# A change to a kernel

A Trainium2 kernel in Tile. Each change is traced through the code before it is run; then its result is given, and at the end why.

## The inputs

From the reference program:

~~~python
D_MODEL = 1024
BATCH = 1
SEQ = 2048
DEPTH = 1
DEC_BATCH = 1
DEC_SEQ = 64
PAST_LEN = 128
CHUNK = 64
Q_BLOCK = 128
A_HEADS = 4
A_QK_DIM = 64
A_V_DIM = 2 * A_QK_DIM
B_HEADS = 8
B_DIM = 64
A_WIDTH = A_HEADS * A_V_DIM
B_WIDTH = B_HEADS * B_DIM
MIX_WIDTH = A_WIDTH + B_WIDTH
ROT_DIM = A_QK_DIM // 4
ROPE_THETA = 500000.0
EPS = 1e-6
A_QK_WIDTH = A_HEADS * 2 * A_QK_DIM
IN_WIDTH = 2 * A_QK_WIDTH + 2 * A_WIDTH + 4 * B_WIDTH + B_HEADS
FORGET_BIAS = 3.0
kernel_name = "hybrid_diff_fox_stream_step"
F32 = jnp.float32
_first_inputs = setup_inputs
~~~

The reference program's inputs, by name, type and shape:

~~~text
x_prompt: float32 [1, 2048, 1024]
x_sample: float32 [1, 64, 1024]
cache_a_k: float32 [1, 1, 128, 4, 2, 64]
cache_a_v: float32 [1, 1, 128, 4, 128]
cache_b_k: float32 [1, 1, 128, 8, 64]
cache_b_v: float32 [1, 1, 128, 8, 64]
cache_b_logf: float32 [1, 1, 128, 8]
c_prompt: float32 [1, 1024]
c_sample: float32 [1, 1024]
norm_g: float32 [1, 1024]
w_ada: float32 [1, 1024, 3072]
b_ada: float32 [1, 3072]
w_in: float32 [1, 1024, 4104]
b_f: float32 [1, 8]
qn_a: float32 [1, 64]
kn_a: float32 [1, 64]
lam_q1: float32 [1, 64]
lam_k1: float32 [1, 64]
lam_q2: float32 [1, 64]
lam_k2: float32 [1, 64]
subln_g: float32 [1, 128]
qn_b: float32 [1, 64]
kn_b: float32 [1, 64]
w_out: float32 [1, 1024, 1024]
~~~

## The kernel

This version passes the check below. Parts that the changes do not touch are left out, as marked.

~~~python
from contextlib import ExitStack
import numpy as np
import concourse.bass as bass
import concourse.bass_isa as bass_isa
import concourse.tile as tile
from concourse import mybir
from concourse._compat import with_exitstack
F32 = mybir.dt.float32
F16 = mybir.dt.float16
BF16 = mybir.dt.bfloat16
I32 = mybir.dt.int32
AF = mybir.ActivationFunctionType
ALU = mybir.AluOpType
AX = mybir.AxisListType.X
PSUM = bass.MemoryType.PSUM
DRAM = bass.MemoryType.DRAM
D = 1024
KC = 8
# ... lines 19 to 26 left out
class Plan:
# ... lines 28 to 39 left out
    class Op:
        __slots__ = ("eng", "calls", "pos", "dur", "acc", "tiles", "preds", "succs", "npred", "rt", "start", "end", "idx", "hw", "prio", "first", "kind", "new", "dma", "block")
    class Eng:
        def __init__(self, plan, name, real):
            self._p, self._n, self._r = plan, name, real
# ... lines 45 to 48 left out
    def __init__(self, nc):
        self.ops, self.pos, self.tiles = [], -1e6, {}
        self.tags = {}
        self.pe, self.act, self.dve, self.pool, self.sp = (
            Plan.Eng(self, n, e) for n, e in zip(Plan.ENGINES, (nc.tensor, nc.scalar, nc.vector, nc.gpsimd, nc.sync)))
        self._mask = {}
        self.fresh, self.first, self.name = True, False, "start"
# ... lines 56 to 61 left out
        self.tiles[t.tensor.name] = info
        return t
    def event(self, pos, first=False, name="start"):
        self.pos, self.fresh, self.first, self.name = pos, True, first, name
    def access(self, ap):
# ... lines 67 to 69 left out
        if info["space"] == bass.MemoryType.DRAM:
            key = (tuple(ap.ap), ap.offset, "d")
            m = self._mask.get(key)
            if m is None:
                offs = [ap.offset]
                for st_, c in list(ap.ap)[:-1]:
                    offs = [o + st_ * i for o in offs for i in (range(c) if st_ else (0,))]
                st_, c = list(ap.ap)[-1]
# ... lines 78 to 86 left out
        dims = list(ap.ap)
        key = (tuple(dims), ap.offset, size)
        got = self._mask.get(key)
        if got is None:
            pst, pn = dims[0]
            p0, off = divmod(ap.offset, pst)
# ... lines 93 to 120 left out
    def record(self, eng, fn, method, a, kw):
# ... lines 122 to 140 left out
        else:
            o = Plan.Op()
            o.eng, o.calls, o.pos, o.dur, o.acc, o.idx, o.hw = eng, [], self.pos, 0.0, [], len(ops), 0.0
            o.first, o.kind = self.first, self.name + " " + eng + " d" * ("dma" in method)
# ... lines 145 to 149 left out
            o.hw, o.dur = dur
            o.block = "transpose" in method
        else:
            o.dur += dur
        o.acc += acc
    @staticmethod
    def run(ap):
        n = 1
        for s, c in reversed(list(ap.ap)[0 if bass.MemoryType.DRAM in str(ap.space) else 1:]):
            if s != n:
                break
            n *= c
        return n
    @staticmethod
    def count(ap):
        n = 1
        for _, c in list(ap.ap)[1:]:
            n *= c
        return n
    def cost(self, eng, method, a, kw, aw, ar):
# ... lines 170 to 176 stand in the diff
                return 625.0, 112.0 * n / 128 * list(ar[0].ap)[0][1] / 128
            ap, out = list(aw[0].ap), aw[0]
            src = ar[0]
            tot = 1
            for _, c in ap:
                tot *= c
            size = 4 if "32" in str(out.dtype) else 2
            row = size * min(self.run(x) for x in (out, src))
            return 450.0, tot * size / 360.0 * max(1.0, 512.0 / max(row, 64))
        if eng == "ACT":
            x = sum(93 for k in ("scale", "bias", "accum_out") if self.is_ap(kw.get(k)))
            if "Ln" in str(kw["func"]):
                x += 2560
            return 0.833 * n + (50 if psum(ar[0]) else 93) + x
        sc = sum(1 for k in ("scalar", "scalar1", "scalar2", "scale") if self.is_ap(kw.get(k)))
        if eng == "DVE":
            f32 = all("32" in str(x.dtype) and not psum(x) for x in aw[:1] + ar[:1])
            if method in ("tensor_scalar", "tensor_copy") and f32 and "accum_out" not in kw:
                return 66 + 0.521 * n + 62 * sc
# ... lines 196 to 207 left out
    def link(self):
        for o in self.ops:
# ... lines 210 to 223 left out
            for t in o.tiles:
                if t["seq"] is None:
                    seq = self.tags[t["tag"]][1]
                    t["seq"], t["first"] = len(seq), o
# ... lines 228 to 344 left out
    def prioritize(self, actual=False):
        t, at = 0.0, []
# ... lines 347 to 353 left out
        for (space, tag), (bufs, tiles) in self.tags.items():
            for a, b in zip(tiles, tiles[bufs:]):
                reuse[id(a)] = b["first"]
        for o in reversed(self.ops):
            if o.eng != "PE":
# ... lines 359 to 366 left out
                o.prio = -1e9 if o.first else d + self.SHIFT.get(o.kind, 0.0)
# ... lines 368 to 372 left out
def hybrid_layer_kernel(ctx: ExitStack, tc: tile.TileContext, x_prompt, x_sample, cache_a_k, cache_a_v,
# ... lines 374 to 378 left out
    plan = Plan(nc)
    pe, act, dve, pool, sp = plan.pe, plan.act, plan.dve, plan.pool, plan.sp
# ... lines 381 to 396 left out
    sb = ctx.enter_context(tc.tile_pool(name="sb", bufs=1))
    ps = ctx.enter_context(tc.tile_pool(name="ps", bufs=1, space=PSUM))
    dr = ctx.enter_context(tc.tile_pool(name="dr", bufs=1, space=DRAM))
    def st(shape, dt, name, tag=None, bufs=None):
        return plan.tile(sb, "SB", shape, dt, name, tag or name, bufs or 1)
    def S_tile(name):
        return plan.tile(ps, bass.MemoryType.PSUM, [128, 1024], F32, name, "S", 2)
    def Q_tile(name):
        return plan.tile(ps, bass.MemoryType.PSUM, [128, 512], F32, name, "qkv", 3)
    def O_tile(name):
        return plan.tile(ps, bass.MemoryType.PSUM, [128, 512], F32, name, "po", 1)
    hT_d = [plan.tile(dr, bass.MemoryType.DRAM, [128, 16, 256], F16, f"hTd{j}", f"hTd{j}", 1) for j in range(NB)]
    og_d = [plan.tile(dr, bass.MemoryType.DRAM, [256 if j < NB else TS, D], F32, f"ogd{j}", f"ogd{j}", 1) for j in range(NSL)]
    mod_d = plan.tile(dr, bass.MemoryType.DRAM, [2, 2, D], F32, "mod_d", "mod_d", 1)
    gate_d = plan.tile(dr, bass.MemoryType.DRAM, [2, D], F32, "gate_d", "gate_d", 1)
    nck_d = plan.tile(dr, bass.MemoryType.DRAM, [8, T], F32, "nck_d", "nck_d", 1)
    ncks_d = plan.tile(dr, bass.MemoryType.DRAM, [8, PAST + TS], F32, "ncks_d", "ncks_d", 1)
    def sigma(bound, name, tag=None, bufs=1, floor=True):
# ... lines 415 to 419 left out
        dve.tensor_scalar(out=s[:, 0:1], in0=e, scalar1=-1, scalar2=268 << 23, op0=ALU.mult, op1=ALU.add)
        dve.tensor_scalar(out=s[:, 1:2], in0=e, scalar1=14 << 23, scalar2=None, op0=ALU.subtract)
        return s.bitcast(F32)
    ring = [st([128, 2, WW], F16, f"wc{i}") for i in range(17)]
    free = list(range(17))
# ... lines 425 to 428 left out
    def w_load(g, k):
# ... lines 430 to 432 left out
        rows = w_in[k * 128:(k + 1) * 128, :]
        if g < 4:
            sp.dma_start(out=t[:, WF:WW].rearrange("p (s c) -> p s c", s=4),
                         in_=rows[:, 0:2048].rearrange("p (s c) -> p s c", s=4)[:, :, g * 128:(g + 1) * 128])
        else:
            p = g - 4
            sp.dma_start(out=t[:, WF:WF + 384].rearrange("p (s c) -> p s c", s=3),
                         in_=rows[:, 2048:3584].rearrange("p (s c) -> p s c", s=3)[:, :, p * 128:(p + 1) * 128])
            sp.dma_start(out=t[:, WF + 384:WW], in_=rows[:, 3592 + p * 128:3592 + (p + 1) * 128])
    f_box = []
    def f_load():
        f_box.append(st([128, KC, WF], F32, "fcols", tag="rt", bufs=1))
        sp.dma_start(out=f_box[0], in_=w_in[:, 3584:3592].rearrange("(k p) f -> p k f", p=128))
    def f_copy():
        for k in range(KC):
# ... lines 448 to 451 left out
    def w_max(g, k):
        if k == 0:
            wmx[g] = st([128, KC], F32, f"wmx{g}", tag="wmx", bufs=2)
        dve.tensor_reduce(out=wmx[g][:, k:k + 1], in_=rawv(g, k), axis=AX, op=ALU.max, apply_absolute_value=True)
    def w_sigma(g):
        m = st([128, 2], F32, f"wm1_{g}", tag="wm1", bufs=2)
        dve.tensor_reduce(out=m[:, 0:1], in_=wmx[g], axis=AX, op=ALU.max)
# ... lines 459 to 465 left out
    def w_unscale(g):
        u, s = usc[g], wsig[g]
        dve.tensor_scalar(out=u[:, 1:2], in0=s[:, 1:2], scalar1=sig_h[:, 1:2], scalar2=None, op0=ALU.mult)
        dve.tensor_scalar(out=u[:, 2:3], in0=u[:, 1:2], scalar1=0.5, scalar2=None, op0=ALU.mult)
        dve.tensor_scalar(out=u[:, 3:4], in0=s[:, 0:1], scalar1=sig_h[:, 0:1], scalar2=float(2.0 ** -25),
                          op0=ALU.mult, op1=ALU.mult)
    def w_coef(g):
        u = usc[g]
        if g < 4:
# ... lines 475 to 478 left out
            pool.tensor_scalar(out=sgw[g], in0=subg, scalar1=u[:, 5:6], scalar2=0.0, op0=ALU.mult, op1=ALU.add)
# ... lines 480 to 482 left out
    def w_split(g, k):
# ... lines 484 to 488 left out
        if g == 0:
            act.activation(out=hi, in_=src, func=AF.Copy, scale=usc[g][:, 0:1])
            dve.scalar_tensor_tensor(out=lo, in0=src, scalar=usc[g][:, 0:1], in1=hi, op0=ALU.mult, op1=ALU.subtract)
        else:
            pool.tensor_scalar(out=src, in0=src, scalar1=usc[g][:, 0:1], scalar2=0.0, op0=ALU.mult, op1=ALU.add)
            act.activation(out=hi, in_=src, func=AF.Copy)
            pool.tensor_tensor(out=lo, in0=src, in1=hi, op=ALU.subtract)
        free.append(raw.pop((g, k)))
    def w_free(g):
        for k in range(KC):
            free.append(next(i for i in range(17) if ring[i] is wsp[g, k]))
            del wsp[g, k]
    plan.event(-100, True)
    for k in range(W_FIRST):
        w_load(0, k)
    cc = st([128, 2, KC], F32, "cc")
    sp.dma_start(out=cc[:, 0, :], in_=c_prompt[0].rearrange("(p k) -> p k", k=KC))
    sp.dma_start(out=cc[:, 1, :], in_=c_sample[0].rearrange("(p k) -> p k", k=KC))
    wada_v = w_ada.rearrange("(p k) n -> p k n", k=KC)
    ADA_TAGS = (("PB", 2),) * 2 + (("E", 3),) * 3 + (("PT", 3),) * 3
    ada_w = {}
    def load_ada(n):
        tag, bufs = ADA_TAGS[n]
        hf, k = n // 4, 2 * (n % 4)
        t = ada_w[n] = st([128, 2, 2, 512], F32, f"wada{n}", tag=tag, bufs=bufs)
        for i in range(2):
            sp.dma_start(out=t[:, i], in_=wada_v[:, k + i, 0:2 * D].rearrange("p (s c) -> p s c", s=2)[:, :, hf * 512:hf * 512 + 512])
    bada = st([1, 2 * D], F32, "bada", tag="hT", bufs=2)
    sp.dma_start(out=bada, in_=b_ada[0:1, 0:2 * D])
    ident = st([128, 128], F32, "ident")
# ... lines 519 to 521 left out
    ones = st([1, 8], F32, "ones")
    dve.memset(ones, 1.0)
# ... lines 524 to 529 left out
    grow = st([128, 512], F32, "grow", tag="qd", bufs=1)
    cst = st([128, 3 * 128], F32, "cst", tag="u", bufs=2)
    sp.dma_start(out=cst, in_=consts[:, 0:384])
    for hf in range(2):
        sp.dma_start(out=grow[64 * hf + 32:64 * hf + 34, :], in_=norm_g[0:1, hf * 512:hf * 512 + 512].partition_broadcast(2))
    dve.tensor_copy(ident, cst[:, 0:128])
# ... lines 536 to 541 left out
        sp.dma_start(out=subg, in_=subln_g[0:1, :].partition_broadcast(128))
        sp.dma_start(out=bf_b, in_=b_f[0:1, :].partition_broadcast(128))
        dve.tensor_copy(mask_b16, cst[:, 128:384].rearrange("p (a b) -> p a b", a=2))
        dve.tensor_copy(maskS, cst[0:64, 256:320])
    cth = st([128, 2, KC], F32, "cth")
    cs = st([128, KC, 2], F32, "cs")
    act.activation(out=cth, in_=cc, func=AF.Tanh, scale=0.5)
    dve.scalar_tensor_tensor(out=cth, in0=cth, scalar=1.0, in1=cc, op0=ALU.add, op1=ALU.mult)
    dve.tensor_scalar(out=cs.rearrange("p k i -> p i k"), in0=cth, scalar1=0.5, scalar2=None, op0=ALU.mult)
# ... lines 551 to 557 left out
    def make_coefs():
        sqk = {}
        for i in range(4):
            b = st([128, 1], F32, f"gb{i}")
            dve.tensor_reduce(out=b, in_=g4[:, i, :], axis=AX, op=ALU.max, apply_absolute_value=True)
            dve.tensor_scalar(out=b, in0=b, scalar1=12.0, scalar2=None, op0=ALU.mult)
            sqk[i] = sigma(b, f"sg{i}")
        for b in range(2):
            sq, sk = sqk[2 * b], sqk[2 * b + 1]
            gt = st([128, 4, 64], F32, f"gain{b}")
            dve.tensor_scalar(out=gt[:, 0:2, :], in0=g4[:, 2 * b:2 * b + 1, :].broadcast_to([128, 2, 64]),
                              scalar1=sq[:, 0:1], scalar2=None, op0=ALU.mult)
            dve.tensor_copy(gt[:, 2:4, :], g4[:, 2 * b + 1:2 * b + 2, :].broadcast_to([128, 2, 64]))
            gain[b] = gt
            cf = st([128, 4], F32, f"cf{b}")
            dve.tensor_scalar(out=cf[:, 1:2], in0=sq[:, 1:2], scalar1=-0.125, scalar2=None, op0=ALU.mult)
            dve.tensor_scalar(out=cf[:, 0:1], in0=cf[:, 1:2], scalar1=sk[:, 1:2], scalar2=None, op0=ALU.mult)
            dve.tensor_scalar(out=cf[:, 3:4], in0=sq[:, 0:1], scalar1=-8.0, scalar2=None, op0=ALU.mult)
            dve.tensor_scalar(out=cf[:, 2:3], in0=cf[:, 3:4], scalar1=sk[:, 0:1], scalar2=None, op0=ALU.mult)
            nalpha[b], nalphaS[b], ninva[b], ninvaS[b] = cf[:, 0:1], cf[:, 1:2], cf[:, 2:3], cf[:, 3:4]
            sigk[b] = sk[:, 0:1]
        for i in range(2):
            dve.tensor_tensor_reduce(out=lt, in0=lamv[:, 2 * i, :], in1=lamv[:, 2 * i + 1, :], scale=1.0, scalar=0.0,
                                     op0=ALU.mult, op1=ALU.add, accum_out=lam[:, i:i + 1])
        act.activation(out=lam[:, 0:2], in_=lam[:, 0:2], func=AF.Exp)
        dve.tensor_scalar(out=lam[:, 2:3], in0=lam[:, 0:1], scalar1=lam[:, 1:2], scalar2=float(LAM_INIT),
                          op0=ALU.subtract, op1=ALU.add)
        dve.memset(lams[:, 0:1], 1.0)
        dve.tensor_scalar(out=lams[:, 1:2], in0=lam[:, 2:3], scalar1=-1.0, scalar2=None, op0=ALU.mult)
        dve.tensor_tensor(out=lam[:, 3:4], in0=lam[:, 2:3], in1=lams[:, 1:2], op=ALU.max)
        dve.tensor_scalar(out=lam[:, 3:4], in0=lam[:, 3:4], scalar1=1.0, scalar2=1.0 / P14, op0=ALU.add, op1=ALU.mult)
        dve.reciprocal(out=lam[:, 4:5], in_=ilamc)
        dve.tensor_scalar(out=lamc, in0=lams, scalar1=lam[:, 4:5], scalar2=None, op0=ALU.mult)
        dve.tensor_scalar(out=subg, in0=subg, scalar1=float(1.0 - LAM_INIT), scalar2=None, op0=ALU.mult)
        dve.tensor_scalar(out=subgS, in0=subg[0:64], scalar1=0.5, scalar2=None, op0=ALU.mult)
    mod_ps = {}
    WARM0, WARM1 = 9, 10
    modr = st([128, 512], F32, "modr", tag="sq", bufs=1)
    gsP = st([128, D], F32, "gsP", tag="nk", bufs=5)
    gsS = st([64, D], F32, "gsS", tag="nk", bufs=5)
# ... lines 598 to 625 stand in the diff
            sp.dma_start(out=mod_d[:, s, hf * 512:hf * 512 + 512], in_=modr[c:c + 2, :])
    def mod_load(i):
        for s in range(2):
            t = ((shP, gsP), (shS, gsS))[i][s]
            sp.dma_start(out=t, in_=mod_d[i:i + 1, s, :].partition_broadcast(128 - 64 * i))
    def warm(n):
        for _ in range(n):
            pe.matmul(mod_ps["w"], ident_b, ident_b.unsqueeze(1).broadcast_to([128, 4, 128]), start=True, stop=True)
    def gate_load(k):
        if k == 0:
            mod_ps["b"] = st([1, D], F32, "badag", tag="xh", bufs=2)
            sp.dma_start(out=mod_ps["b"], in_=b_ada[0:1, 2 * D:3 * D])
        ada_w["g", k] = st([128, D], F32, f"wadag{k}", tag="nk", bufs=5)
        sp.dma_start(out=ada_w["g", k], in_=wada_v[:, k, 2 * D:3 * D])
    def gate_mm(k):
        if k == 0:
            mod_ps["g"] = Q_tile("gatep")
        for c in range(4):
            p, cols = mod_ps["g"][32 * c:32 * c + 2, 0:256], slice(c * 256, c * 256 + 256)
            pe.matmul(p, cs[:, k, :], ada_w["g", k][:, cols], start=(k == 0), stop=False)
            if k == KC - 1:
                pe.matmul(p, ones[0:1, 0:2], mod_ps["b"][0:1, cols], start=False, stop=True)
    def gate_out():
        r = st([128, 256], F32, "gaterow", tag="skq", bufs=1)
        for c in range(4):
            a = slice(32 * c, 32 * c + 2)
            act.activation(out=r[a, :], in_=mod_ps["g"][a, 0:256], func=AF.Copy)
            sp.dma_start(out=gate_d[:, c * 256:c * 256 + 256], in_=r[a, :])
    x_t, hT = {}, {}
    XE = 1
    hTs = st([128, 16, 64], F16, "hTs")
    def x_load(j, t):
        P = 128 if j < NB else TS
        if 0 < j <= XE:
            if t == 0:
                x_t[j] = st([128, 2, D], F32, f"x{j}", tag="E", bufs=3)
            x_t[j, t] = x_t[j][:, t, :]
        else:
            x_t[j, t] = st([128, D], F32, f"x{j}_{t}", tag="xh", bufs=2)
        src = xp[(2 * j + t) * 128:(2 * j + t + 1) * 128, :] if j < NB else xs
        sp.dma_start(out=x_t[j, t][0:P, :], in_=src)
    hrs, hhl = {}, {}
    def h_stat(j, t):
        P = 128 if j < NB else TS
        junk = st([128, D], F32, f"junk{j}_{t}", tag="nk", bufs=5)
        r = st([128, 2], F32, f"hr{j}_{t}", tag="hr", bufs=4)
        x = x_t[j, t][0:P, :]
        act.activation(out=junk[0:P, :], in_=x, func=AF.Square, accum_out=r[0:P, 0:1])
# ... lines 674 to 696 stand in the diff
        gs, sh = (gsP, shP) if j < NB else (gsS, shS)
        dve.scalar_tensor_tensor(out=x, in0=x, scalar=hrs[j, t][0:P, 1:2], in1=gs[0:P, :], op0=ALU.mult, op1=ALU.mult)
        dve.tensor_tensor(out=x, in0=x, in1=sh[0:P, :], op=ALU.add)
    def h_split(j, t):
        P = 128 if j < NB else TS
        x = x_t[j, t][0:P, :].rearrange("p (k c) -> p k c", c=128)
        hl = st([128, KC, 2, 128], F16, f"hl{j}_{t}", tag="PB", bufs=2)
        act.activation(out=hl[0:P, :, 0, :], in_=x, func=AF.Copy, scale=sig_h[0:P, 0:1])
        dve.scalar_tensor_tensor(out=hl[0:P, :, 1, :], in0=x, scalar=sig_h[0:P, 0:1], in1=hl[0:P, :, 0, :], op0=ALU.mult, op1=ALU.subtract)
        hhl[j, t] = hl
    def h_trans(j, t):
        if j < NB:
            if t == 0:
                hT[0, j] = st([128, 16, 256], F16, f"hT0_{j}", tag="hT", bufs=2)
            sp.dma_start_transpose(out=hT[0, j][:, :, t * 128:(t + 1) * 128],
                                   in_=hhl.pop((j, t)).rearrange("p k a b -> p (k a b)"))
            if t == 1:
                h_store(j)
        else:
            sp.dma_start_transpose(out=hTs, in_=hhl.pop((j, t))[0:TS].rearrange("p k a b -> p (k a b)"))
    def h_store(j):
        for a in range(0, 16, 8):
            sp.dma_start(out=hT_d[j][:, a:a + 8, :], in_=hT[0, j][:, a:a + 8, :])
    def h_load(g, j):
        hT[g, j] = st([128, 16, 256], F16, f"hT{g}_{j}", tag="hT", bufs=2)
        sp.dma_start(out=hT[g, j], in_=hT_d[j])
# ... lines 723 to 729 stand in the diff
    for n in range(8):
        load_ada(n)
        if n in (3, 5):
            x_load(0, (n - 3) // 2)
    plan.event(-100, name="first w")
    f_copy()
    for k in range(KC):
        w_max(0, k)
    w_sigma(0)
    for k in range(KC):
        w_split(0, k)
# ... lines 741 to 746 stand in the diff
            mod_mm(hf, k)
            if 8 * hf + k >= WARM0:
                plan.event(-95.5 + 8 * hf + k)
# ... lines 750 to 757 stand in the diff
        warm(3)
    plan.event(-79, name="second x")
    mod_load(0)
    for j in range(1, XE + 1):
        for t in range(2):
# ... lines 763 to 778 stand in the diff
    ropeP = st([128, NT, 2, 16], F32, "ropeP")
    sp.dma_start(out=ropeP, in_=rope.rearrange("(t p) a b -> p t a b", p=128))
    ropeS = st([64, 1, 2, 16], F32, "ropeS")
    sp.dma_start(out=ropeS, in_=rope[PAST:PAST + TS].unsqueeze(1))
    load_small()
    make_coefs()
    w_coef(0)
    mod_load(1)
    lf = st([128, NT + 1, 8], F32, "lf")
    dve.memset(lf[:, NT, :], 0.0)
    qk_ps, z_ps, g1_t, u_t, n_t = {}, {}, {}, {}, {}
    qT, KT, VT, qd_t, kd_t, rs_t = {}, {}, {}, {}, {}, {}
    def inp(g, j, t, k0, k1):
        if k0 == 0:
            qk_ps[g, j, t] = Q_tile(f"q{g}_{j}_{t}")
            if g == 0 and j == 0 and t == 0:
                qk_ps["f"] = Q_tile("qf")
        p = qk_ps[g, j, t]
        for k in range(k0, k1):
            w = wsp[g, k]
            hi, lo = w[:, 0, WF:WW], w[:, 1, WF:WW]
            if j < NB:
                h, c = hT[g, j], slice(t * 128, t * 128 + 128)
# ... lines 802 to 804 left out
                if g == 0:
                    pe.matmul(f_cols(2 * j + t), h0, w[:, :, 0:WF], start=(k == 0), stop=False)
                    pe.matmul(f_cols(2 * j + t)[:, 0, :], h1, w[:, 0, 0:WF], start=False, stop=(k == KC - 1))
                pe.matmul(p, h1, hi, start=False, stop=(k == KC - 1))
            else:
                h = hTs[:, 2 * k:2 * k + 2, :].rearrange("p a b -> p (a b)")
                pe.matmul(p, h, hi, start=(k == 0), stop=(k == KC - 1))
# ... lines 812 to 814 left out
                if g == 0:
                    pe.matmul(f_cols(2 * j), h, w[:, :, 0:WF], start=(k == 0), stop=(k == KC - 1))
    def f_cols(i):
        return qk_ps["f"][:, i * 2 * WF:(i + 1) * 2 * WF].rearrange("p (a f) -> p a f", f=WF)
    def f_evac():
        s = usc[0]
        p = qk_ps["f"][:, 0:NT * 2 * WF].rearrange("p (t a f) -> p t a f", a=2, f=WF)
        act.activation(out=lf[:, 0:NT, :], in_=p[:, :, 1, :], func=AF.Copy, scale=s[:, 1:2])
        dve.scalar_tensor_tensor(out=lf[:, 0:NT, :], in0=p[:, :, 0, :], scalar=s[:, 1:2], in1=lf[:, 0:NT, :], op0=ALU.mult, op1=ALU.add)
        p = f_cols(NT)
        m = st([64, 3, WF], F32, "lowf")
        act.activation(out=m[:, 0:2, :], in_=p[64:128], func=AF.Copy, scale=s[64:128, 1:2])
        act.activation(out=m[:, 2, :], in_=p[0:64, 1, :], func=AF.Copy, scale=s[0:64, 1:2])
        dve.scalar_tensor_tensor(out=lf[0:64, NT, :], in0=p[0:64, 0, :], scalar=s[0:64, 1:2], in1=m[:, 0, :], op0=ALU.mult, op1=ALU.add)
        for i in (1, 2):
            dve.tensor_tensor(out=lf[0:64, NT, :], in0=lf[0:64, NT, :], in1=m[:, i, :], op=ALU.add)
    def u_tile(g, j):
        return st([128, 2, 384], F32, f"u{g}_{j}", tag="xh" if (g > 1 or g == 1 and j >= 6) and j % 2 else "u", bufs=2)
    def q_evac(g, j, t):
# ... lines 834 to 836 left out
        act.activation(out=u[:, t, :], in_=qk_ps[g, j, t][:, 0:384], func=AF.Copy, scale=s)
    def z_post(g, j, t):
# ... lines 839 to 842 left out
        act.activation(out=w, in_=z, func=AF.Tanh, scale=usc[g][:, 2:3])
        dve.scalar_tensor_tensor(out=w, in0=w, scalar=1.0, in1=z, op0=ALU.add, op1=ALU.mult)
        qk_ps.pop((g, j, t))
        if t == 1 and g < 4:
            pool.tensor_tensor(out=g1_t[g, j], in0=g1_t[g, j], in1=sgw[g].unsqueeze(1).broadcast_to([128, 2, 128]), op=ALU.mult)
    def q_evac_s(g):
        u = u_t[g, NB] = u_tile(g, NB)
        m = st([64, 512], F32, f"lowr{g}", tag="sq", bufs=1)
        p, s = qk_ps.pop((g, NB, 0)), usc[g]
        act.activation(out=m, in_=p[64:128, :], func=AF.Copy, scale=s[64:128, 1:2])
        for t, a, b in ((0, 0, 384), (1, 384, 512)):
            dve.scalar_tensor_tensor(out=u[0:64, t, 0:b - a], in0=p[0:64, a:b], scalar=s[0:64, 1:2], in1=m[:, a:b], op0=ALU.mult, op1=ALU.add)
    def z_post_s(g):
# ... lines 856 to 858 left out
        act.activation(out=w, in_=z, func=AF.Tanh, scale=0.5)
        dve.scalar_tensor_tensor(out=w, in0=w, scalar=1.0, in1=z, op0=ALU.add, op1=ALU.mult)
# ... lines 861 to 864 left out
    def out_rows(ap, g, j):
        c = slice((g % 4) * 128, (g % 4) * 128 + 128)
# ... lines 867 to 869 left out
    def ep_square(g, j):
        P, nt = dims(j)
        u = u_t[g, j]
        sp.dma_start(out=out_rows(ovs[g // 4, int(j == NB)], g, j), in_=u[0:P, 0:nt, 256:384])
        sq = st([128, 2, 256], F32, f"sq{g}_{j}", tag="sq", bufs=1)
        act.activation(out=sq[0:P, 0:nt, :], in_=u[0:P, 0:nt, 0:256], func=AF.Square)
        r = rs_t[g, j] = st([128, 8], F32, f"rs{g}_{j}", tag="rs", bufs=2)
        dve.tensor_reduce(out=r[0:P, 0:4 * nt], in_=sq[0:P, 0:nt, :].rearrange("p t (a d) -> p (t a) d", d=64), axis=AX, op=ALU.add)
    def ep_rstd(g, j):
# ... lines 879 to 881 left out
        pool.tensor_scalar(out=rr, in0=rr, scalar1=1.0 / 64, scalar2=EPS, op0=ALU.mult, op1=ALU.add)
        pool.tensor_tensor(out=rr, in0=rr, in1=mhalf[0:P, 0:4 * nt], op=ALU.pow)
    def ep_v(g, j):
        u = u_t[g, j]
        hf, b0 = (2 * j) // 8, (2 * j) % 8
        if b0 == 0:
            VT[g, hf] = st([128, 8, 2, 128], F16, f"VT{g}_{hf}", tag="VT", bufs=3)
        v = VT[g, hf]
        sv = usc[g][:, 3:4]
        if g < 4:
            src = u[:, :, 256:384]
            hi, lo = v[:, b0:b0 + 2, 0, :], v[:, b0:b0 + 2, 1, :]
            act.activation(out=hi, in_=src, func=AF.Copy, scale=sv)
            dve.scalar_tensor_tensor(out=lo, in0=src, scalar=sv, in1=hi, op0=ALU.mult, op1=ALU.subtract)
        else:
            for s in range(2):
                src = u[:, :, 256 + s * 64:256 + (s + 1) * 64]
                hi, lo = v[:, b0:b0 + 2, s, 0:64], v[:, b0:b0 + 2, s, 64:128]
                act.activation(out=hi, in_=src, func=AF.Copy, scale=sv)
                dve.scalar_tensor_tensor(out=lo, in0=src, scalar=sv, in1=hi, op0=ALU.mult, op1=ALU.subtract)
    def ep_apply(g, j):
# ... lines 903 to 906 left out
        rb = r[0:P, 0:4 * nt].rearrange("p (t a) -> p t a", t=nt).unsqueeze(3).broadcast_to([P, nt, 4, 64])
        dve.tensor_tensor(out=n, in0=n, in1=rb, op=ALU.mult)
    def ep_gain(g, j):
# ... lines 910 to 912 left out
        gb = gain[g // 4][0:P].rearrange("p a d -> p (a d)").unsqueeze(1).broadcast_to([P, nt, 256])
        pool.tensor_tensor(out=n, in0=n, in1=gb, op=ALU.mult)
        if g < 4:
            tb = ropeP[:, 2 * j:2 * j + 2] if j < NB else ropeS
            t1 = st([128, 2, 2, 4, 16], F32, f"rt{g}_{j}", tag="rt", bufs=1)
            for t in range(nt):
                x = u[0:P, t, 0:256].rearrange("p (a d) -> p a d", d=64)
                a, b = t1[0:P, 0, t], t1[0:P, 1, t]
                bc = lambda ap: ap.unsqueeze(1).broadcast_to([P, 4, ap.shape[-1]])
# ... lines 922 to 924 left out
                pool.tensor_tensor(out=x[:, :, 0:16], in0=a, in1=b, op=ALU.add)
    def ep_kout(g, j):
        P, nt = dims(j)
        sp.dma_start(out=out_rows(oks[g // 4, int(j == NB)], g, j), in_=u_t[g, j][0:P, 0:nt, 128:256])
    def ep_hi(g, j):
        u = u_t[g, j]
        qd = st([128, 2, 2, 2, 2, 64], F16, f"qd{g}_{j}", tag="qd", bufs=1)
        kd = st([128, 2, 2, 2, 64], F16, f"kd{g}_{j}", tag="kd", bufs=1)
        qd_t[g, j], kd_t[g, j] = qd, kd
        for t in range(2):
            q = u[:, t, 0:128].rearrange("p (a d) -> p a d", d=64).unsqueeze(2).broadcast_to([128, 2, 2, 64])
            act.activation(out=qd[:, t, :, 0], in_=q, func=AF.Copy)
        k = u[:, :, 128:256].rearrange("p t (a d) -> p t a d", d=64)
        act.activation(out=kd[:, :, :, 0, :], in_=k, func=AF.Copy, scale=sigk[g // 4])
    def ep_lo(g, j):
        u, qd, kd = u_t[g, j], qd_t[g, j], kd_t[g, j]
        for t in range(2):
            q = u[:, t, 0:128].rearrange("p (a d) -> p a d", d=64).unsqueeze(2).broadcast_to([128, 2, 2, 64])
            pool.tensor_tensor(out=qd[:, t, :, 1], in0=q, in1=qd[:, t, :, 0], op=ALU.subtract)
            k = u[:, t, 128:256].rearrange("p (a d) -> p a d", d=64)
            dve.scalar_tensor_tensor(out=kd[:, t, :, 1, :], in0=k, scalar=sigk[g // 4], in1=kd[:, t, :, 0, :],
                                     op0=ALU.mult, op1=ALU.subtract)
    def ep_trans(g, j):
        hf, b0 = (2 * j) // 8, (2 * j) % 8
        if b0 == 0:
            KT[g, hf] = st([128, 8, 2, 128], F16, f"KT{g}_{hf}", tag="KT", bufs=3)
        sp.dma_start_transpose(out=KT[g, hf][:, b0:b0 + 2].rearrange("p b s t -> p (b s) t"),
                               in_=kd_t.pop((g, j)).rearrange("p t s h d -> p (t s h d)"))
        q = st([128, 8, 128], F16, f"qT{g}_{j}", tag="qT", bufs=2)
        sp.dma_start_transpose(out=q, in_=qd_t.pop((g, j)).rearrange("p t s h w d -> p (t s h w d)"))
# ... lines 955 to 965 left out
    def qk_chunk(g, j, t, s, ci):
        i = 2 * j + t
        c0, w = chunks(i)[ci]
        Sp = S_tile(f"S{g}_{i}_{s}_{ci}")
# ... lines 970 to 972 left out
        for hl in range(2):
            for p0, pw in pieces:
                pe.matmul(Sp[:, p0:p0 + pw], qT[g, j][:, t * 4 + s * 2 + hl, :],
                          kt[:, p0 // 128:(p0 + pw) // 128, s, :], start=(hl == 0), stop=(hl == 1))
                if last and hl == 0 and p0 + pw == w:
                    m0 = 64 if g < 4 else 0
                    pe.matmul(Sp[:, w - 128 + m0:w], ident_b, mask_b16[:, g // 4, m0:128], start=False, stop=False)
        if ci == 0:
            E_t[g, i, s] = st([128, 2048], F32, f"E{g}_{i}_{s}", tag="E", bufs=3)
# ... lines 982 to 985 left out
        E, sm = E_t[g, i, s], st_t[g, i, s]
        m = sm[:, 2 * s + ci:2 * s + ci + 1]
        init = 3e38 if ci == 0 else sm[:, 2 * s:2 * s + 1]
        if g < 4:
            dve.tensor_scalar(out=E[:, c0:c0 + w], in0=Sp[:, 0:w], scalar1=nalpha[0], scalar2=init,
                              op0=ALU.mult, op1=ALU.min, accum_out=m)
        else:
            dve.tensor_tensor_reduce(out=E[:, c0:c0 + w], in0=Sp[:, 0:w], in1=nk_t[g, s, ci][:, 0:w], scale=nalpha[1],
                                     scalar=init, op0=ALU.add, op1=ALU.min, accum_out=m)
    def row_exp(g, i, s):
        L = (i + 1) * 128
        E, sm = E_t[g, i, s], st_t[g, i, s]
        n = 2 * s + len(chunks(i)) - 1
        act.activation(out=E[:, 0:L], in_=E[:, 0:L], func=AF.Exp, scale=-1.0, bias=sm[:, n:n + 1],
                       accum_out=sm[:, 4 + s:5 + s])
    def PB_new(g, i, s):
        PB_t[g, i, s] = st([128, 16, 2, 128], F16, f"PB{g}_{i}_{s}", tag="PB", bufs=2)
# ... lines 1003 to 1014 left out
    def row_hi_B(g, i, s):
        nb = i + 1
        E, sm, PB = E_t[g, i, s], st_t[g, i, s], PB_new(g, i, s)
        if on_pool(i, s):
            pool.tensor_scalar(out=E[:, 0:nb * 128], in0=E[:, 0:nb * 128], scalar1=sm[:, 6:7], scalar2=0.0, op0=ALU.mult, op1=ALU.add)
            act.activation(out=PB[:, 0:nb, 0, :], in_=E[:, 0:nb * 128].rearrange("p (b c) -> p b c", c=128), func=AF.Copy)
            return
        act.activation(out=PB[:, 0:nb, 0, :], in_=E[:, 0:nb * 128].rearrange("p (b c) -> p b c", c=128), func=AF.Copy,
                       scale=sm[:, 6:7])
    def row_lo_B(g, i, s):
        nb = i + 1
        E, sm, PB = E_t.pop((g, i, s)), st_t.pop((g, i, s)), PB_t[g, i, s]
        if on_pool(i, s):
            pool.tensor_tensor(out=PB[:, 0:nb, 1, :], in0=E[:, 0:nb * 128].rearrange("p (b c) -> p b c", c=128), in1=PB[:, 0:nb, 0, :], op=ALU.subtract)
            return
        dve.scalar_tensor_tensor(out=PB[:, 0:nb, 1, :], in0=E[:, 0:nb * 128].rearrange("p (b c) -> p b c", c=128),
                                 scalar=sm[:, 6:7], in1=PB[:, 0:nb, 0, :], op0=ALU.mult, op1=ALU.subtract)
    def row_t_A(g, i):
        L = (i + 1) * 128
        act.activation(out=E_t[g, i, 1][:, 0:L], in_=E_t[g, i, 1][:, 0:L], func=AF.Copy, scale=st_t[g, i, 0][:, 7:8])
    def row_a_A(g, i):
        L = (i + 1) * 128
        E1, E2 = E_t.pop((g, i, 0)), E_t[g, i, 1]
        dve.scalar_tensor_tensor(out=E2[:, 0:L], in0=E1[:, 0:L], scalar=st_t[g, i, 0][:, 6:7], in1=E2[:, 0:L],
                                 op0=ALU.mult, op1=ALU.add)
    def row_hi_A(g, i):
        nb = i + 1
        act.activation(out=PB_new(g, i, 0)[:, 0:nb, 0, :], in_=E_t[g, i, 1][:, 0:nb * 128].rearrange("p (b c) -> p b c", c=128),
                       func=AF.Copy)
    def row_lo_A(g, i):
        nb = i + 1
        E2, PB = E_t.pop((g, i, 1)), PB_t[g, i, 0]
        pool.tensor_tensor(out=PB[:, 0:nb, 1, :], in0=E2[:, 0:nb * 128].rearrange("p (b c) -> p b c", c=128),
                          in1=PB[:, 0:nb, 0, :], op=ALU.subtract)
    def row_trans(g, i, s):
        nb = i + 1
        PB = PB_t.pop((g, i, s))
        PT_t[g, i, s] = st([128, 32, 128], F16, f"PT{g}_{i}_{s}", tag="PT", bufs=3)
        for b0 in range(0, nb, 8):
            b1 = min(nb, b0 + 8)
            sp.dma_start_transpose(out=PT_t[g, i, s][:, 2 * b0:2 * b1, :], in_=PB[:, b0:b1].rearrange("p b h c -> p (b h c)"))
    o_ps, og_t, or_t = {}, {}, {}
    def pv(g, i, s, part, n):
        if part == 0 and s == 0:
            o_ps[g, i] = O_tile(f"o{g}_{i}")
# ... lines 1060 to 1072 left out
    def og_dst(g, j):
        c = slice(g * 128, g * 128 + 128)
# ... lines 1075 to 1080 left out
        sp.dma_start(out=og_dst(g, j), in_=og_t.pop((g, j))[0:P, 0:nt, :])
    def outA_sq(g, i, j, t):
# ... lines 1083 to 1086 left out
        kw = dict(scale=usc[g][0:P, 4:5]) if j < NB else {}
        act.activation(out=og_t[g, j][0:P, t, :], in_=o_ps[g, i][0:P, 0:128], func=AF.Square, accum_out=r[0:P, :], **kw)
        pool.tensor_scalar(out=r[0:P], in0=r[0:P], scalar1=1.0 / 128, scalar2=EPS, op0=ALU.mult, op1=ALU.add)
# ... lines 1090 to 1097 left out
    def outB(g, i, j, t):
# ... lines 1099 to 1103 left out
        act.activation(out=w2, in_=o[:, :, 1, :], func=AF.Copy)
        dve.tensor_tensor(out=w2, in0=o[:, :, 0, :], in1=w2, op=ALU.add)
# ... lines 1106 to 1109 left out
    def smp_load(g):
        c = slice((g % 4) * 128, (g % 4) * 128 + 128)
        kc, vc = (kc_a, vc_a) if g < 4 else (kc_b, vc_b)
        sc["kv"] = st([128, 2, 128], F32, f"skv{g}", tag="skv", bufs=1)
        sp.dma_start(out=sc["kv"][:, 0, :], in_=kc[:, c])
        sp.dma_start(out=sc["kv"][:, 1, :], in_=vc[:, c])
        if g >= 4:
# ... lines 1117 to 1120 left out
            pool.tensor_tensor(out=sc["nk"][:, :, 128:192], in0=sc["nk"][:, :, 128:192],
                               in1=maskS.unsqueeze(1).broadcast_to([64, 2, 64]), op=ALU.add)
# ... lines 1123 to 1131 left out
    def smp_S(g):
        p = S_tile(f"sS{g}")
        b = g // 4
        E = st([128, 2, 256], F32, f"sE{g}", tag="xh", bufs=2)
# ... lines 1136 to 1139 left out
        for s in range(2):
# ... lines 1141 to 1144 left out
            else:
                dve.tensor_tensor_reduce(out=E[0:64, s, 0:192], in0=p[0:64, s * 512:s * 512 + 192], in1=sc["nk"][:, s, :],
                                         scale=nalphaS[1][0:64], scalar=3e38, op0=ALU.add, op1=ALU.min, accum_out=m)
# ... lines 1148 to 1198 left out
        sp.dma_start(out=olf_p[0, 0].rearrange("(t p) h -> p t h", p=128), in_=lf[:, 0:NT, :])
        sp.dma_start(out=olf_s[0, 0], in_=lf[0:TS, NT, :])
    def forget_2():
# ... lines 1202 to 1208 left out
        sp.dma_start(out=tri, in_=consts[:, 384:512])
        sp.dma_start(out=carry, in_=consts[:, 512:640])
        sp.dma_start(out=lfc, in_=cache_b_logf[0, 0])
# ... lines 1212 to 1219 left out
        sp.dma_start(out=nck_d.rearrange("h (t c) -> (h t) c", c=128), in_=cum[0:n, :])
# ... lines 1221 to 1227 left out
        cs = st([8, 192], F32, "cumsr", tag="skq", bufs=1)
        dve.tensor_scalar(out=cs, in0=p2[0:8, 0:192], scalar1=ninvaS[1][0:8], scalar2=None, op0=ALU.mult)
        sp.dma_start(out=ncks_d, in_=cs)
# ... lines 1231 to 1257 left out
        sp.dma_start(out=t, in_=gate_d[i:i + 1, :].partition_broadcast(128))
# ... lines 1259 to 1265 left out
        sp.dma_start(out=ogx[b, t][0:P, :], in_=og_d[b][t * 128:t * 128 + P, :])
    def og_split(b, t):
# ... lines 1268 to 1274 left out
        hl = ogh[b, t] = st([128, KC, 2, 128], F16, f"oghl{b}_{t}", tag=("KT", "VT")[t], bufs=3)
# ... lines 1276 to 1283 left out
        sp.dma_start_transpose(out=dst, in_=ogh.pop((b, t))[0:P].rearrange("p k a b -> p (k a b)"))
# ... lines 1285 to 1320 left out
        sp.dma_start(out=dst, in_=yt)
# ... lines 1322 to 1334 left out
    for ix, g in enumerate(ORDER):
# ... lines 1336 to 1349 left out
        for j in range(NSL):
# ... lines 1351 to 1392 left out
            if j < NB:
                rows = [(t, s) for t in range(2) for s in range(2)]
# ... lines 1395 to 1475 left out
        plan.event(pos, name=fn.__name__ + (" first" if pos < NSL else " last" if pos >= 7 * NSL else ""))
# ... lines 1477 to 1520 left out
~~~

## The check

Each version is built for the chip and then run in the instruction-level simulator with its race detector on. The run must end, and the outputs must be finite and agree with the reference within bounds. A version can fail by a data race, a semaphore race, a deadlock, NaN or inf, wrong values, a read of memory that it has not written, or a refusal by the build. The simulator fills memory that was never written with NaN and refuses most reads of bytes that still belong to an earlier tile. Tile gives a tile its slot at its first write; tiles of one tag take their slots in the order in which the code first writes them, while other ready work may be reordered; a deadlock over slots is found when the kernel is built.

## Change 1, to the kernel above

~~~diff
--- before.py
+++ after.py
@@ -170,7 +170,9 @@
         psum = lambda x: bass.MemoryType.PSUM in str(x.space)
         if eng == "PE":
             n = self.count(aw[0]) * (4 if "float32" in str(ar[0].dtype) else 1)
-            return max(25.0, n / 2.4 * (0.55 if self.count(ar[0]) <= 32 else 1) + 2.5)
+            if self.count(ar[0]) <= 64 and aw[0].offset >= list(aw[0].ap)[0][0]:
+                return 25.0
+            return max(25.0, n / 2.4 + 2.5)
         n = max(self.count(x) for x in aw[:1] + ar[:1])
         if "dma" in method:
             if "transpose" in method:
@@ -598,28 +600,28 @@
     shP = st([128, D], F32, "shP", tag="nk", bufs=5)
     shS = st([64, D], F32, "shS", tag="nk", bufs=5)
     hb = st([128, 8], F32, "hb")
-    dve.memset(hb, 2.0 ** -46)
+    modc = st([128, 2, 17], F32, "modc")
+    dve.memset(modc[:, :, 16:17], 2.0 ** -46)
+    modk = st([128, 2, KC], F32, "modk")
     def mod_mm(hf, k):
         for s in range(2):
             c, o = 32 * (2 * hf + s), s * D + hf * 512
             if k == 0:
-                pe.matmul(mod_ps["p"][c:c + 2, :], ones[0:1, 0:2], bada[0:1, o:o + 512], start=True, stop=False)
-            pe.matmul(mod_ps["p"][c:c + 2, :], cs[:, k, :], ada_w[4 * hf + k // 2][:, k % 2, s, :], start=False, stop=(k == KC - 1))
+                pe.matmul(mod_ps[s][c:c + 2, :], ones[0:1, 0:2], bada[0:1, o:o + 512], start=True, stop=False)
+            pe.matmul(mod_ps[s][c:c + 2, :], cs[:, k, :], ada_w[4 * hf + k // 2][:, k % 2, s, :], start=False, stop=(k == KC - 1))
     def mod_evac(hf):
         a, b = slice(64 * hf, 64 * hf + 2), slice(64 * hf + 32, 64 * hf + 34)
-        p = mod_ps["p"]
-        act.activation(out=modr[a, :], in_=p[a, :], func=AF.Copy)
-        dve.scalar_tensor_tensor(out=modr[b, :], in0=p[b, :], scalar=1.0, in1=grow[b, :], op0=ALU.add, op1=ALU.mult)
-    def mod_max(hf):
+        act.activation(out=modr[a, :], in_=mod_ps[0][a, :], func=AF.Copy)
+        dve.scalar_tensor_tensor(out=modr[b, :], in0=mod_ps[1][b, :], scalar=1.0, in1=grow[b, :], op0=ALU.add, op1=ALU.mult)
+    def mod_cols(hf):
+        if hf == 0:
+            mod_ps["c"] = O_tile("modc")
         for s in range(2):
-            a = slice(64 * hf + 32 * s, 64 * hf + 32 * s + 2)
-            dve.tensor_reduce(out=hb[a, s:s + 1], in_=modr[a, :], axis=AX, op=ALU.max, apply_absolute_value=True)
-    def mod_rows(hf):
-        for s in (1, 0):
             c = 64 * hf + 32 * s
-            p = mod_ps[hf, s] = S_tile(f"mod{s}")[:, 0:512] if hf == 0 else Q_tile("mod2") if s else O_tile("mod3")
             plan.event(plan.pos + 0.1, name="mod")
-            pe.matmul(p, ident[c:c + 2, c:c + 1].broadcast_to([2, 128]), modr[c:c + 2, :], start=True, stop=True)
+            for q in range(4):
+                o = 2 * (8 * s + 4 * hf + q)
+                pe.matmul(mod_ps["c"][:, o:o + 2], modr[c:c + 2, q * 128:(q + 1) * 128], ident[c:c + 2, c:c + 2], start=True, stop=True)
     def mod_store(hf):
         for s in range(2):
             c = 64 * hf + 32 * s
@@ -674,23 +676,22 @@
         pool.tensor_scalar(out=r[0:P, 1:2], in0=r[0:P, 0:1], scalar1=1.0 / D, scalar2=EPS, op0=ALU.mult, op1=ALU.add)
         pool.tensor_tensor(out=r[0:P, 1:2], in0=r[0:P, 1:2], in1=mhalf[0:P, 0:1], op=ALU.pow)
         hrs[j, t] = r
-    def h_first(t, hf):
-        a = slice(hf * 512, hf * 512 + 512)
-        x = x_t[0, t][:, a]
-        dve.scalar_tensor_tensor(out=x, in0=x, scalar=hrs[0, t][:, 1:2], in1=mod_ps[hf, 1], op0=ALU.mult, op1=ALU.mult)
-        dve.tensor_tensor(out=x, in0=x, in1=mod_ps[hf, 0], op=ALU.add)
-    def h_first_split(t, hf):
-        if hf == 0:
-            hhl[0, t] = st([128, KC, 2, 128], F16, f"hl0_{t}", tag="PB", bufs=2)
-        a = slice(4 * hf, 4 * hf + 4)
-        x, hl = x_t[0, t].rearrange("p (k c) -> p k c", c=128)[:, a], hhl[0, t][:, a]
-        act.activation(out=hl[:, :, 0, :], in_=x, func=AF.Copy, scale=sig_h[:, 0:1])
-        dve.scalar_tensor_tensor(out=hl[:, :, 1, :], in0=x, scalar=sig_h[:, 0:1], in1=hl[:, :, 0, :], op0=ALU.mult, op1=ALU.subtract)
-    def h_first_trans(t, hf):
-        if t == 0 and hf == 0:
+    def h0_prep(t):
+        x = x_t[0, t]
+        pool.tensor_scalar(out=x, in0=x, scalar1=hrs[0, t][:, 1:2], scalar2=0.0, op0=ALU.mult, op1=ALU.add)
+        p = S_tile(f"xT{t}")
+        for k in range(KC):
+            pe.transpose(p[:, k * 128:(k + 1) * 128], x[:, k * 128:(k + 1) * 128], ident)
+        if t == 0:
+            hT["x"] = st([128, KC, 256], F32, "xT", tag="E", bufs=3)
+        act.activation(out=hT["x"][:, :, t * 128:(t + 1) * 128], in_=p.rearrange("p (k c) -> p k c", c=128), func=AF.Copy)
+    def h0_make(k):
+        x, s = hT["x"][:, k, :], modk
+        if k == 0:
             hT[0, 0] = st([128, 16, 256], F16, "hT0_0", tag="hT", bufs=2)
-        sp.dma_start_transpose(out=hT[0, 0][:, 8 * hf:8 * hf + 8, t * 128:(t + 1) * 128],
-                               in_=hhl[0, t][:, 4 * hf:4 * hf + 4].rearrange("p k a b -> p (k a b)"))
+        dve.tensor_scalar(out=x, in0=x, scalar1=s[:, 1, k:k + 1], scalar2=s[:, 0, k:k + 1], op0=ALU.mult, op1=ALU.add)
+        act.activation(out=hT[0, 0][:, 2 * k, :], in_=x, func=AF.Copy)
+        dve.tensor_tensor(out=hT[0, 0][:, 2 * k + 1, :], in0=x, in1=hT[0, 0][:, 2 * k, :], op=ALU.subtract)
     def h_make(j, t):
         P = 128 if j < NB else TS
         x = x_t[j, t][0:P, :]
@@ -723,7 +724,7 @@
     def h_same(g, j):
         hT[g, j] = hT[0, j]
     plan.event(-100, True)
-    mod_ps["p"], mod_ps["w"] = Q_tile("modp"), Q_tile("modw")
+    mod_ps[0], mod_ps[1], mod_ps["w"] = Q_tile("modsh"), Q_tile("modsc"), Q_tile("modw")
     for k in range(W_FIRST, KC):
         w_load(0, k)
     f_load()
@@ -741,6 +742,9 @@
     plan.event(-100, name="first x")
     h_stat(0, 0)
     h_stat(0, 1)
+    for t in range(2):
+        plan.event(-97 + 0.1 * t, name="first x")
+        h0_prep(t)
     for hf in range(2):
         for k in range(KC):
             plan.event(-96 + 8 * hf + k)
@@ -750,8 +754,8 @@
                 warm(3)
         plan.event(-95.5 + 8 * hf + 7, name="mod")
         mod_evac(hf)
-        mod_max(hf)
-        mod_rows(hf)
+        mod_cols(hf)
+        plan.event(-79, name="rows")
         mod_store(hf)
     for n in range(WARM1):
         plan.event(-80 + 0.1 * n)
@@ -763,16 +767,16 @@
             x_load(j, t)
             h_stat(j, t)
     plan.event(-70, name="mod")
+    mc = modc[:, :, 0:16].rearrange("p s (k i) -> p s k i", i=2)
+    dve.tensor_copy(modc[:, :, 0:16], mod_ps["c"][:, 0:32].rearrange("p (s n) -> p s n", s=2))
+    dve.tensor_reduce(out=hb[:, 0:2], in_=modc, axis=AX, op=ALU.max, apply_absolute_value=True)
     pool.partition_all_reduce(hb[:, 2:4], hb[:, 0:2], 128, bass_isa.ReduceOp.absmax)
     dve.scalar_tensor_tensor(out=hb[:, 4:5], in0=hb[:, 3:4], scalar=33.0, in1=hb[:, 2:3], op0=ALU.mult, op1=ALU.add)
     sig_h = sigma(hb[:, 4:5], "sig_h", floor=False)
-    for t in range(2):
-        plan.event(-70, name=f"first h{t}")
-        for hf in range(2):
-            h_first(t, hf)
-        for hf in range(2):
-            h_first_split(t, hf)
-            h_first_trans(t, hf)
+    dve.tensor_scalar(out=modk, in0=mc[:, :, :, 0], scalar1=sig_h[:, 0:1], scalar2=None, op0=ALU.mult)
+    for k in range(KC):
+        plan.event(-70 + k, name="first h")
+        h0_make(k)
     plan.event(-50, name="small")
     h_store(0)
     w_unscale(0)
~~~

### Trace

1. Hunks in order.
- a. `cost`: changes the PE time estimate; it affects planning order only.
- b. `hb` loses its memset. New SBUF tiles are `modc` [128,2,17] and `modk` [128,2,8]. `mod_mm` writes two PSUM tiles, `mod_ps[0]` and `mod_ps[1]`, and `mod_evac` reads them. `mod_max` and `mod_rows` give way to `mod_cols`, 16 small matmuls into an `O_tile` (tag "po", 1 slot).
- c. The three `h_first` functions give way to `h0_prep` (Pool scale, PE transposes into tag "S", ACT copy into `xT`, tag "E") and `h0_make` (writes `hT[0,0]`, tag "hT").
- d. Three "qkv" tiles are taken at the start instead of two.
- e. `h0_prep(t)` is called before the `mod_mm` loop.
- f. `mod_cols(hf)` is called, and the plan positions change.
- g. `modc` is filled, `hb[:, 0:2]` is reduced, `modk` is made, and `h0_make` runs for k = 0..7.

2. Does `hb` lose a writer it needs? The reduce writes `hb[:, 0:2]` on all 128 partitions. `partition_all_reduce` then writes 2:4 and the next line writes 4:5. Its input `modc` has columns 0:16 from `tensor_copy` and column 16 from the memset, which supplies the old floor 2^-46. Every byte read has a writer.

3. `mod_mm` partitions, with c = 32·(2hf+s):
- hf=0: s=0 writes `mod_ps[0][0:2]`, s=1 writes `mod_ps[1][32:34]`.
- hf=1: s=0 writes `mod_ps[0][64:66]`, s=1 writes `mod_ps[1][96:98]`.
- `mod_evac` reads a = 0:2 or 64:66 from tile 0 and b = 32:34 or 96:98 from tile 1, which matches.
Each group opens with `start=True` in its own quadrant. PSUM use is S 4 banks, qkv 3 and po 1, which totals 8 as before.

4. Tag "qkv" has three slots, taken by modsh, modsc and modw. The next tiles are `q0_0_0` and `qf`. Modsh and modsc are released after `mod_evac(1)`, and modw after the last `warm`. None of these waits on `inp`, so no cycle forms here.

5. Tag "E" has three slots of 8 KiB. `load_ada` fills them with wada2, wada3 and wada4 (n=2..4), all traced before `h0_prep`. `xT` is 8·256·4 = 8192 bytes, equal to the slot, and becomes the fourth tile of the tag.
- wada2 is read by `mod_mm(0,4)` and `(0,5)`, wada3 by `(0,6)` and `(0,7)`, wada4 by `(1,0)` and `(1,1)`.
- The ACT copy into `xT` must therefore wait for `mod_mm(0,5)`, which is traced after it.
- Those matmuls need `cs`, `bada`, `ones`, the ada DMAs and a qkv slot. `cs` comes from an earlier ACT Tanh and does not depend on the copy.
- On PE, the transposes for t=0 and t=1 take the two "S" slots without waiting for the copy.
- So `mod_mm(0,0..5)` can finish, wada2 is released, and the copy proceeds.
- On ACT, `mod_evac(0)` is behind the copy or is reordered ahead of it; either way it is not needed to free wada2.
The fifth tile, `x1`, needs wada3's slot, which is free after `mod_mm(0,7)`. The later E tiles need `xT` released after `h0_make(7)`, which depends on no later E tile. The order in which `Plan` finally emits these is in lines left out.

6. Tag "hT" has two slots, `bada` and then `hT0_0`, as before. `h0_make` writes rows 2k and 2k+1 over all 256 columns. For k=0..7 that covers rows 0..15 before `h_store(0)`. High parts sit at even rows and low parts at odd rows, the same `(k a)` order that the DMA transpose produced.

7. `h0_prep` operands.
- The Pool op works on SBUF only, with scalar `hrs[0,t][:,1:2]` written by `h_stat`.
- The transposes take fp32 `x`, fp32 `ident` and an fp32 PSUM output. Each output is 128 columns, 512 bytes; k=0..3 fall in the first bank and k=4..7 in the second.
- All use K=128, the whole array, and nothing accumulates.
- The ACT copy reads the full tile after all eight transposes.
`xT[p,k,t·128+c]` is then feature k·128+p of token c, and the step closes clean.

8. Values of `mod_cols`. The product `modr[c:c+2, q·128:(q+1)·128].T @ ident[c:c+2, c:c+2]` is [128,2], with column i holding row i (0 prompt, 1 sample). The offset is o = 2(8s+4hf+q).
- (s0,hf0,q0) gives 0, (s0,hf1,q3) gives 14, (s1,hf0,q0) gives 16 and (s1,hf1,q3) gives 30.
- Columns 0:32 are written once each, as s·16 + 2k + i with k = 4hf+q, which matches `mc`.
- Each `start=True` clears bits, not data, and no group accumulates, so earlier columns survive.
- `h0_make` computes x·rstd·(scale·σ) + shift·σ, with s=1 the scale and s=0 the shift, the same quantity as the old `h_first` and split.
- The maximum covers both rows i, as `mod_max` did.

9. Which row tiles write the `modc` bank? The stationary operand starts at partition c: 0 and 32 for hf=0, 64 and 96 for hf=1. K is 2, so each matmul occupies one 32-row strip. The Trainium skill's page "TensorE: Matmul & The Clock Gate" states that the row position follows the operands' start partition, and that matmuls in distinct row groups run concurrently.
- All 16 outputs are `mod_ps["c"][:, o:o+2]`: partitions 0..127 of one bank, so all four quadrants.
- For hf=0, s=0,q=3 writes columns 6:8 from row tile 0, and s=1,q=0 writes columns 16:18 from row tile 32, into the same bank and quadrants.
- Does anything order them? They have different inputs (`modr[0:2]` from ACT, `modr[32:34]` from DVE) and disjoint output columns, so no data dependence joins them. Two PE writes get queue order only.
- The `plan.event` between the two values of s starts a new planning op; the printed lines add no wait there.

10. Is queue order enough? The Trainium skill's page "PSUM — Partial Sum Buffer" says different row tiles cannot use one bank at the same time and that software must synchronise them. It reports error 1004 at four or more columns, and silently wrong sums at one or two. Here the width is two.
- Matmuls complete in order, but that does not stop their writes from overlapping in time.
- The removed `mod_rows` gave each (hf,s) its own tile: two S tiles, a Q tile and an O tile. That separation is gone.
- A warm matmul into modw placed in between adds no semaphore either. The hf=1 pair (rows 64 and 96) repeats the conflict.
The pair is unordered, and this is a bank conflict.

11. Remaining reads. `tensor_copy` reads `mod_ps["c"][:, 0:32]` as its single PSUM input, after all 16 writes. The "po" slot is then freed well before `pv`. `modk` reads the strided `mc[:, :, :, 0]`, fp32 and element aligned. SBUF growth is 136 + 64 bytes a partition before padding.

12. Weighing. Values, coverage and operands close in steps 2, 3 and 6 to 8. The "E" slot wait in step 5 resolves on the printed lines and remains only a possible build deadlock. The unsynchronised writes from row tiles 0 and 32, and 64 and 96, into the single `modc` bank have no ordering on any schedule that the printed lines give. The forecast is a PSUM bank conflict, first met in `mod_cols(0)`.

Verdict before the run: it fails with a data race (chance of passing: 22 in 100).

### Result

The version failed with a data race.

~~~text
PsumBankConflict: PSUM bank conflict (core 0): PE WRITE(modc_158) and the earlier PE WRITE(modc_158) both use PSUM bank 7, partitions 0-31, and nothing orders them: the earlier instruction is PE instruction #52 and engine PE is only synchronized with PE instructions through #30. PSUM collision: two Tensor Engine matmuls from different row tiles (stationary operands at SBUF partitions 0 and 32, tiling mode 32x128) write the same PSUM bank quadrant (partitions 0-127 and 0-127) without ordering. The PE array runs different row tiles of one tiling mode concurrently; on trn2 this is NRT error 1004 (PSUM_COLLISION) at 4 or more fp32 columns per matmul and silently wrong sums at 1-2 columns.
Prior Instruction I-2958 :  PE Matmult out=[dt.float32@modc_158_set+6:[[512, 128], [1, 2]]] in=[dt.float32@ident_105_set:[[128, 2], [1, 2]], dt.float32@modr_123_set+384:[[512, 2], [1, 128]]] start_tensor_calc=True stop_tensor_calc=True tile_size=(32, 128) tile_position=(0, 0) 
Current Instruction I-2959 :  PE Matmult wait:S[DVE_49]>=35 out=[dt.float32@modc_158_set+16:[[512, 128], [1, 2]]] in=[dt.float32@ident_105_set+4128:[[128, 2], [1, 2]], dt.float32@modr_123_set+16384:[[512, 2], [1, 128]]] start_tensor_calc=True stop_tensor_calc=True tile_size=(32, 128) tile_position=(32, 0) 
~~~

## Trying a fix

Steps 9 and 10 found it: `modc_158` in bank 7, written at +6 by I-2958 from SBUF partition 0 and at +16 by I-2959 from partition 32. Each of the four row tiles needs its own bank; the two "S" slots provide four.

~~~diff
--- before.py
+++ after.py
@@ -615,12 +615,11 @@
         dve.scalar_tensor_tensor(out=modr[b, :], in0=mod_ps[1][b, :], scalar=1.0, in1=grow[b, :], op0=ALU.add, op1=ALU.mult)
     def mod_cols(hf):
-        if hf == 0:
-            mod_ps["c"] = O_tile("modc")
+        mod_ps["c", hf] = S_tile(f"modcp{hf}")
         for s in range(2):
             c = 64 * hf + 32 * s
             plan.event(plan.pos + 0.1, name="mod")
             for q in range(4):
-                o = 2 * (8 * s + 4 * hf + q)
-                pe.matmul(mod_ps["c"][:, o:o + 2], modr[c:c + 2, q * 128:(q + 1) * 128], ident[c:c + 2, c:c + 2], start=True, stop=True)
+                o = 512 * s + 2 * q
+                pe.matmul(mod_ps["c", hf][:, o:o + 2], modr[c:c + 2, q * 128:(q + 1) * 128], ident[c:c + 2, c:c + 2], start=True, stop=True)
     def mod_store(hf):
         for s in range(2):
@@ -769,5 +768,6 @@
     plan.event(-70, name="mod")
     mc = modc[:, :, 0:16].rearrange("p s (k i) -> p s k i", i=2)
-    dve.tensor_copy(modc[:, :, 0:16], mod_ps["c"][:, 0:32].rearrange("p (s n) -> p s n", s=2))
+    for hf in range(2):
+        dve.tensor_copy(modc[:, :, 8 * hf:8 * hf + 8], mod_ps["c", hf].rearrange("p (s n) -> p s n", s=2)[:, :, 0:8])
     dve.tensor_reduce(out=hb[:, 0:2], in_=modc, axis=AX, op=ALU.max, apply_absolute_value=True)
     pool.partition_all_reduce(hb[:, 2:4], hb[:, 0:2], 128, bass_isa.ReduceOp.absmax)
~~~

Rows 0, 32, 64 and 96 now write four different banks, and the two copies rebuild the same 16 columns per `s`. PSUM still totals eight banks. The new tiles follow `xT0` and `xT1` in tag "S", so `mod_cols` waits for the ACT copies, which need only `mod_mm(0, 5)` and earlier transposes; no cycle shows. The changed order of planned work, or a later fault hidden by the abort, remains the risk. Chance of passing: 77 in 100.

The patched version passed the check.

The pass confirms that separate banks cure the conflict and that `mod_cols` behind `xT0` and `xT1` in tag "S" gives no deadlock; the patched version was not run on a chip. "Each of the four row tiles needs its own bank" is too strong: a real wait between the row tiles would also do. Given up are the independence of `mod_cols` from the ACT copies, for which it now waits, and the single `tensor_copy`, now two. The order in which `Plan` emits these operations stands in lines left out, so the absence of a deadlock rests on the run.

## Why change 1 failed

The deciding rule comes from the Trainium skill's "PSUM — Partial Sum Buffer": different row tiles must not write one bank and quadrant at once without synchronisation. Before the change, `mod_rows` used the same row tiles but gave each (hf, s) its own PSUM tile.

A chip is exposed as well: at two columns the message gives silently wrong sums (not run).

The trace in hindsight. Step 9 decided it by finding the row tiles and the shared bank, and step 10 supplied the rule. Both hold. Step 5 left the emission order of `Plan` to lines left out; the first build already showed that the slot waits on tags "E" and "qkv" gave no deadlock. The value arguments of steps 7 and 8 could be tested only once the conflict was gone, and the outputs of the patched version, which replaces the column offsets of step 8, agree with the reference. The first run stopped before the repeat at rows 64 and 96; in the patched version those rows write two banks of their own.

To carry over. When a change packs the outputs of several small-K matmuls into one PSUM tile, list the start partition of each stationary operand. If two differ within one tiling mode and the outputs share a bank and quadrant, look for a separate PSUM bank, a real wait or an explicit drain, because PE queue order does not keep row tiles of one tiling mode apart.
